# A change to a kernel

A Trainium2 kernel in Tile. Each change is traced through the code before it is run; then its result is given, and at the end why.

## The inputs

From the reference program:

~~~python
D_MODEL = 1024
BATCH = 1
SEQ = 256
DEPTH = 2
HEAD_DIM = 64
RWKV_HEADS = 8
RWKV_DIM = RWKV_HEADS * HEAD_DIM
DECAY_LORA = 64
ICLR_LORA = 64
GATE_LORA = 128
GA_Q_HEADS = 8
GA_KV_HEADS = 2
WA_Q_HEADS = 8
WA_KV_HEADS = 2
WINDOW = 128
BLOCK = 128
GRID_W = 64
ROPE_THETA = 10000.0
D_FF = 2816
N_BRANCH = 3
NORM_EPS = 1e-6
LNX_EPS = HEAD_DIM * 1e-5
NEG_INF = -1e30
RWKV_SPLITS = (RWKV_DIM, RWKV_DIM, RWKV_DIM, DECAY_LORA, DECAY_LORA, ICLR_LORA, ICLR_LORA, GATE_LORA)
RWKV_COLS = 3 * RWKV_DIM + 2 * DECAY_LORA + 2 * ICLR_LORA + GATE_LORA
GA_COLS = (GA_Q_HEADS + 2 * GA_KV_HEADS) * HEAD_DIM
WA_COLS = (WA_Q_HEADS + 2 * WA_KV_HEADS) * HEAD_DIM
GATE_COLS = N_BRANCH * D_MODEL
IN_COLS = RWKV_COLS + GA_COLS + WA_COLS + GATE_COLS
kernel_name = 'hybrid_rwkv7_axial_gqa_swa_macaron'
~~~

The reference program's inputs, by name, type and shape:

~~~text
x: float32 [1, 256, 1024]
ffn1_norm: float32 [2, 1024]
ffn1_w_up: float32 [2, 1024, 5632]
ffn1_w_down: float32 [2, 2816, 1024]
mix_norm: float32 [2, 1024]
w_in: float32 [2, 1024, 6528]
rwkv_mu: float32 [2, 1920]
rwkv_w0: float32 [2, 2, 512]
rwkv_w2: float32 [2, 2, 64, 512]
rwkv_a0: float32 [2, 2, 512]
rwkv_a2: float32 [2, 2, 64, 512]
rwkv_g2: float32 [2, 128, 512]
rwkv_k_k: float32 [2, 512]
rwkv_k_a: float32 [2, 512]
rwkv_r_k: float32 [2, 8, 64]
rwkv_lnx_g: float32 [2, 512]
rwkv_lnx_b: float32 [2, 512]
ga_q_norm: float32 [2, 64]
ga_k_norm: float32 [2, 64]
wa_sink: float32 [2, 8]
w_o_rwkv: float32 [2, 512, 1024]
w_o_ga: float32 [2, 512, 1024]
w_o_wa: float32 [2, 512, 1024]
w_out: float32 [2, 1024, 1024]
ffn2_norm: float32 [2, 1024]
ffn2_w_up: float32 [2, 1024, 5632]
ffn2_w_down: float32 [2, 2816, 1024]
final_norm: float32 [1024]
~~~

## The kernel

This version passes the check below. Parts that the changes do not touch are left out, as marked.

~~~python
from contextlib import ExitStack
import numpy as np
import concourse.bass as bass
import concourse.tile as tile
from concourse import mybir
F32 = mybir.dt.float32
F32R = mybir.dt.float32r
AF = mybir.ActivationFunctionType
ALU = mybir.AluOpType
AX = mybir.AxisListType
PSUM = bass.MemoryType.PSUM
D = 1024
S = 256
DFF = 2816
EPS = 1e-6
NRAW, NHI, NLO = 4, 4, 4
class Net:
    def __init__(self, ctx, tc, a, out):
        self.tc, self.nc, self.a, self.out = tc, tc.nc, a, out
        nc = tc.nc
        self.base = ctx.enter_context(tc.tile_pool(name="base", bufs=1))
        self.wp = ctx.enter_context(tc.tile_pool(name="wp", bufs=1))
        self.ps = ctx.enter_context(tc.tile_pool(name="ps", bufs=4, space=PSUM))
        b = self.base
        self.x = b.tile([128, 2, D], F32, name="x_res")
        self.hT = [b.tile([128, 8, S], F32R, name=f"hT{i}") for i in range(2)]
# ... lines 27 to 33 stand in the diff
            for j in range(2):
# ... lines 35 to 40 stand in the diff
        c = 0
        for s in srcs:
            shp = s.shape
            n = 1
            for d in shp[1:]:
                n *= d
            dst = raw[:, c:c + n]
            if len(shp) == 3:
                dst = dst.rearrange("p (k c) -> p k c", k=shp[1])
            nc.sync.dma_start(out=dst, in_=s)
            c += n
        hi = self.wp.tile([128, 1024], F32R, name="w_hi", tag="w_hi", bufs=NHI)
        lo = self.wp.tile([128, 1024], F32R, name="w_lo", tag="w_lo", bufs=NLO)
        nc.scalar.activation(hi[:, :c], raw[:, :c], AF.Copy)
# ... lines 55 to 61 stand in the diff
        mm(out, xh, wl, start=False, stop=False)
        mm(out, xl, wh, start=False, stop=stop)
    def acc(self, shape, name):
        return self.ps.tile(shape, F32, name=name, tag="acc", bufs=4)
    def bank(self, shape, name):
        return self.ps.tile(shape, F32, name=name, tag="aux", bufs=4)
    def split_T(self, src, n, dst, k0, ts, scale=1.0):
        nc = self.nc
        for j in range(0, n, 4):
# ... lines 71 to 77 stand in the diff
        nc = self.nc
        nc.scalar.activation(hi, pv, AF.Copy, scale=scale)
        if scale == 1.0:
            nc.vector.tensor_tensor(lo, pv, hi.bitcast(F32), ALU.subtract)
        else:
            nc.vector.scalar_tensor_tensor(lo, pv, scale, hi.bitcast(F32), ALU.mult, ALU.subtract)
    def gain(self, src, alloc):
        t = alloc()
        self.nc.sync.dma_start(out=t[:, 0:D], in_=src.unsqueeze(0).to_broadcast([128, D]))
        return t
    def normed(self, t, g):
        nc = self.nc
        h = g[:, D * (t + 1):D * (t + 2)]
        ss = self.wp.tile([128, 1], F32, name="ss", tag="ss", bufs=2)
        rs = self.wp.tile([128, 1], F32, name="rs", tag="rs", bufs=2)
        nc.scalar.activation(h, self.x[:, t, :], AF.Square, accum_out=ss)
        nc.gpsimd.tensor_scalar(ss, ss, 1.0 / D, EPS, ALU.mult, ALU.add)
# ... lines 95 to 97 left out
    def norm_T(self, t, g):
        self.split_T(self.normed(t, g), 8, self.hT, 0, slice(128 * t, 128 * t + 128))
    def store(self, t, g):
        self.nc.sync.dma_start(out=self.out[0, 128 * t:128 * t + 128, :], in_=self.normed(t, g))
    def follow(self, nxt, alloc):
        g = self.gain(nxt, alloc)
        last = len(nxt.shape) == 1 and nxt is self.a["final_norm"]
        return (lambda t: self.store(t, g)) if last else (lambda t: self.norm_T(t, g))
    def down(self, yT, w, nk, scale, then, tail=4):
        nc = self.nc
        acc = [[self.acc([128, 512], f"dn{t}{h}") for h in range(2)] for t in range(2)]
        held = []
        for k in range(nk):
            u = self.unit(w[128 * k:128 * k + 128, :])
            if k >= nk - tail:
                held.append((k, u))
                continue
            for t in range(2):
                for h in range(2):
                    self.mm3(acc[t][h], yT, k, slice(128 * t, 128 * t + 128), u, slice(512 * h, 512 * h + 512), k == 0, False)
        for t in range(2):
            for h in range(2):
                for k, u in held:
                    self.mm3(acc[t][h], yT, k, slice(128 * t, 128 * t + 128), u, slice(512 * h, 512 * h + 512), k == 0, k == nk - 1)
                xs = self.x[:, t, 512 * h:512 * h + 512]
                nc.vector.scalar_tensor_tensor(xs, acc[t][h], scale, xs, ALU.mult, ALU.add)
            then(t)
    def ffn(self, l, which, nxt, head=None, then=None):
        nc, a, tc = self.nc, self.a, self.tc
        wu, wd = a[f"{which}_w_up"][l], a[f"{which}_w_down"][l]
        with tc.tile_pool(name="ffn", bufs=1) as fp:
# ... lines 129 to 135 left out
            for g in range(6):
# ... lines 137 to 139 left out
                def one(kind, first):
                    res = [self.acc([128, 512], f"up{kind}{t}") for t in range(2)]
                    units = []
                    for kp in range(4):
                        rows = slice(256 * kp, 256 * kp + 256)
                        if kind < 2:
                            c0 = DFF * kind + 512 * g
                            u = self.unit(wu[rows, c0:c0 + 512].rearrange("(k p) c -> p k c", p=128))
                        else:
                            u = self.unit(*[wu[256 * kp + 128 * kk:256 * kp + 128 * kk + 128, :].rearrange("p (two c) -> p two c", two=2)[:, :, 2560:] for kk in range(2)])
                        units.append(u)
                        if not first:
                            for kk in range(2):
                                for t in range(2):
                                    k = 2 * kp + kk
                                    self.mm3(res[t], self.hT, k, slice(128 * t, 128 * t + 128), u, slice(512 * kk, 512 * kk + 512), k == 0, k == 7)
                    if first:
                        for t in range(2):
                            for k in range(8):
                                self.mm3(res[t], self.hT, k, slice(128 * t, 128 * t + 128), units[k // 2], slice(512 * (k % 2), 512 * (k % 2) + 512), k == 0, k == 7)
                    return res
                if g < 5:
                    gate = one(0, g == 0)
                    up = one(1, False)
                    gs, us = slice(0, 512), slice(0, 512)
                else:
                    gate = up = one(2, False)
                    gs, us = slice(0, 256), slice(256, 512)
                for t in range(2):
                    sg, av = sgv[0][(2 * g + t) % 3], sgv[1][(2 * g + t) % 3]
                    nc.scalar.activation(sg[:, :ng], gate[t][:, gs], AF.Silu)
# ... lines 171 to 176 stand in the diff
QKV0, GATE0 = 1920, 3456
def load_consts(n):
    nc, a, b = n.nc, n.a, n.base
    n.mask = b.tile([128, 128], F32, name="mask")
    n.eye2 = b.tile([128, 64], F32, name="eye2")
    n.bones = b.tile([128, 128], F32, name="bones")
    hl = b.tile([128, 4], F32, name="hsel")
    n.hsel, n.lane = hl[:, 0:2], hl[:, 2:4]
# ... lines 185 to 187 left out
class Mixer:
    def __init__(self, n, l, mp):
        self.n, self.l, self.mp, self.nc, self.a = n, l, mp, n.nc, n.a
        for x in ("w2", "a2", "g2", "par", "c1", "c2", "wa0h", "kah", "ka1"):
            setattr(self, x, getattr(n, x))
    def t(self, shape, name, tag=None, bufs=1, dt=F32):
        return self.mp.tile(shape, dt, name=name, tag=tag or name, bufs=bufs)
    @staticmethod
    def load_params(n, l):
        nc, a, b = n.nc, n.a, n.base
        if l == 0:
            n.w2, n.a2, n.g2 = (b.tile([128, 512], F32, name=x) for x in ("w2", "a2", "g2"))
            n.par = b.tile([128, R_N], F32, name="par")
# ... lines 201 to 203 left out
        prow = n.wp.tile([128, 1024], F32, name="prow", tag="w_raw", bufs=NRAW)[:R_N, :128]
        r = 0
        for nm, k in PARTS:
            src = a[nm][l]
            if len(src.shape) == 2:
                src = src.rearrange("h c -> (h c)")
            nc.scalar.dma_start(out=prow[r:r + k, :], in_=src.rearrange("(n p) -> n p", p=128))
            r += k
        nc.scalar.dma_start(out=n.w2, in_=a["rwkv_w2"][l].rearrange("d j c -> (d j) c"))
# ... lines 213 to 219 stand in the diff
        v(n.c1, par[:, 0:15], -1.0, 1.0, ALU.mult, ALU.add)
        v(n.c2, par[:, 0:15], 0.5, None, ALU.mult)
        v(n.wa0h, par[:, 15:31], 0.5, None, ALU.mult)
        v(n.kah, par[:, R_KA:R_KA + 4], 0.5, None, ALU.mult)
        v(n.ka1, par[:, R_KA:R_KA + 4], -0.5, 1.0, ALU.mult, ALU.add)
    def proj(self, c0, first=False, lo=None):
        n, w = self.n, self.a["w_in"][self.l]
        res = [n.acc([128, 512], f"pj{t}") for t in range(2)]
        units = []
        for kp in range(4):
            u = n.unit(w[256 * kp:256 * kp + 256, c0:c0 + 512].rearrange("(k p) c -> p k c", p=128), lo_engine=lo)
            units.append(u)
            if not first:
                for kk in range(2):
                    for t in range(2):
                        k = 2 * kp + kk
                        n.mm3(res[t], n.hT, k, slice(128 * t, 128 * t + 128), u, slice(512 * kk, 512 * kk + 512), k == 0, k == 7)
        if first:
            for t in range(2):
                for k in range(8):
                    n.mm3(res[t], n.hT, k, slice(128 * t, 128 * t + 128), units[k // 2], slice(512 * (k % 2), 512 * (k % 2) + 512), k == 0, k == 7)
        return res
    def qkv(self):
        nc = self.nc
        att = self.t([128, 16 * 256], "att", tag="Z")
        self.qk = att[:, 0:3072].rearrange("p (t c) -> p t c", t=2)
        split = self.t([128, 8 * 256], "qkT", tag="merged", dt=F32R)
        self.kT = split[:, 0:1024].rearrange("p (i k s) -> p i k s", i=2, k=2)
# ... lines 248 to 251 left out
        self.P = [at2[:, 1664 + 512 * i:2176 + 512 * i].rearrange("p (t s) -> p t s", t=2) for i in range(4)]
# ... lines 253 to 258 left out
        self.PT = [at3[:, 704 + 512 * i:1216 + 512 * i].rearrange("p (t s) -> p t s", t=2) for i in range(2)]
        self.sq = at3[:, 704:1344]
        self.rope.append(at3[:, 1728:1984].rearrange("p (i t c) -> p i t c", i=2, t=2))
# ... lines 262 to 277 left out
        for i in range(3):
            r = self.proj(QKV0 + 512 * i, first=(i == 0))
            for t in range(2):
                nc.scalar.activation(self.qk[:, t, 512 * i:512 * i + 512], r[t], AF.Copy)
    def attention(self, kind):
        nc, n = self.nc, self.n
        V = nc.vector
        o = 768 * kind
        qk = self.qk
        if kind == 0:
            ss = self.sm[:, 0:20].rearrange("p (t h) -> p t h", t=2)
            rs = self.sm[:, 20:40].rearrange("p (t h) -> p t h", t=2)
            for t in range(2):
                nc.scalar.activation(self.sq, qk[:, t, 0:640], AF.Square)
                V.tensor_reduce(ss[:, t], self.sq.rearrange("p (h c) -> p h c", c=64), AX.X, ALU.add)
            nc.gpsimd.tensor_scalar(self.sm[:, 0:20], self.sm[:, 0:20], 1.0 / 64, EPS, ALU.mult, ALU.add)
            nc.gpsimd.tensor_tensor(self.sm[:, 20:40], self.sm[:, 0:20], n.mhalf[:, 0:1].to_broadcast([128, 20]), ALU.pow)
        for t in range(2):
            x = qk[:, t, o:o + 640]
# ... lines 297 to 307 left out
            for h0, h1, C, Sn in secs:
                m = h1 - h0
                for r in range(nr):
                    for h in range(2):
                        dst = slice(32 * r + f * h, 32 * r + f * h + f)
                        src = slice(32 * r + f * (1 - h), 32 * r + f * (1 - h) + f)
                        V.tensor_tensor(t2h[:, h0:h1, dst], xh[:, h0:h1, src], Sn[:, dst].unsqueeze(1).to_broadcast([128, m, f]), ALU.mult)
            V.tensor_tensor(xh[:, 8:10, :], xh[:, 8:10, :], secs[-1][2].unsqueeze(1).to_broadcast([128, 2, 64]), ALU.mult)
            V.tensor_tensor(x[:, 512:640], x[:, 512:640], self.t2[:, 512:640], ALU.add)
            V.tensor_tensor(x[:, 0:512], t1, self.t2[:, 0:512], ALU.add)
            if kind == 0:
                V.tensor_tensor(xh, xh, rs[:, t].unsqueeze(2).to_broadcast([128, 10, 64]), ALU.mult)
# ... lines 320 to 326 stand in the diff
            nc.scalar.activation(self.kT[E[0], 0, kv, :], src, AF.Copy)
            nc.scalar.activation(self.kT[E[1], 0, kv, :], src, AF.Copy)
            for i in range(2):
                V.tensor_tensor(self.kT[E[i], 1, kv, :], src, self.kT[E[0], 0, kv, :].bitcast(F32), ALU.subtract)
        yT = [self.t([128, 4, S], f"yT{i}", tag=f"yT{i}", bufs=2, dt=F32R) for i in range(2)]
        self.yT[kind] = yT
        sm = self.sm
# ... lines 334 to 340 stand in the diff
                nc.scalar.activation(q[ep, e, :], p[ep, :256], AF.Copy)
                V.tensor_tensor(q[eo, e, :], p[ep, :256], q[ep, e, :].bitcast(F32), ALU.subtract)
        def soft(h):
            pr, e, kv = h // 2, h % 2, h // 4
            sc = n.bank([128, 2, 256], "sc")
# ... lines 346 to 352 stand in the diff
            c = 40 + 8 * (h % 4)
            mx, nm, den = sm[:, c:c + 2], sm[:, c + 2:c + 4], sm[:, c + 4:c + 6]
            V.tensor_reduce(mx, sc, AX.X, ALU.max)
            if kind == 1:
                V.scalar_tensor_tensor(nm, mx, 0.125, self.sink[:, h:h + 1].to_broadcast([128, 2]), ALU.mult, ALU.max)
# ... lines 358 to 360 left out
            P = self.P[h % 4]
            for t in range(2):
                nc.scalar.activation(P[:, t, :], sc[:, t, :], AF.Exp, scale=0.125, bias=nm[:, t:t + 1], accum_out=den[:, t:t + 1])
            if kind == 1:
                es = sm[:, c + 6:c + 8]
                nc.scalar.activation(es, nm, AF.Exp, bias=self.sink[:, h:h + 1])
                V.tensor_tensor(den, den, es, ALU.add)
            V.reciprocal(den, den)
            for t in range(2):
                V.tensor_scalar(P[:, t, :], P[:, t, :], den[:, t:t + 1], None, ALU.mult)
        def pv(pr):
            kv = pr // 2
            for e in range(2):
                P = self.P[(2 * pr + e) % 4]
# ... lines 375 to 386 stand in the diff
        soft(1)
        for pr in range(4):
            if pr < 3:
                qsplit(pr + 1)
                soft(2 * pr + 2)
                yield
                soft(2 * pr + 3)
            pv(pr)
            yield
    def rwkv_begin(self):
        nc, n, w = self.nc, self.n, self.a["w_in"][self.l]
        self.RKV = self.t([128, 3, 4, S], "RKV")
        self.LG = self.t([128, 3, S], "LG")
        scr = self.t([128, 520], "projpad", tag="gth", bufs=2)
        pad = [scr[:, 260 * i:260 * i + 258] for i in range(2)]
        scr2 = self.t([128, 512], "projsum", tag="kas", bufs=2)
# ... lines 403 to 407 left out
    def rwkv_proj(self, g):
        nc, n, w = self.nc, self.n, self.a["w_in"][self.l]
        if True:
            nch = 3 if g == 3 else 4
            wd = 128 * nch
            acc = [n.acc([128, 512], f"rk{j}") for j in range(nch)]
            units = []
            for kp in range(4):
                u = n.unit(w[256 * kp:256 * kp + 256, 512 * g:512 * g + wd].rearrange("(k p) c -> p k c", p=128))
                units.append(u)
            for kp in range(4):
                for j in range(nch):
# ... lines 420 to 426 stand in the diff
                        mm(o, wl, n.hT[0][:, k, :], start=False, stop=(k == 7))
            for j in range(nch):
                ch = 4 * g + j
                dst = self.LG[:, j, :] if g == 3 else self.RKV[:, g, j, :]
                i = self.npad = self.npad + 1
                p = self.pads[i % 2]
                nc.scalar.activation(p[:, 1:257], acc[j][:, :S], AF.Copy)
                nc.scalar.activation(dst, acc[j][:, :S], AF.Copy, scale=self.c1[:, ch:ch + 1])
                tt = self.shts[i % 2]
                nc.gpsimd.tensor_tensor(tt, p[:, 0:256], p[:, 2:258], ALU.add)
                nc.vector.scalar_tensor_tensor(dst, tt, self.c2[:, ch:ch + 1], dst, ALU.mult, ALU.add)
    def lora_act(self):
        nc = self.nc
        nc.scalar.activation(self.LG[:, 0, :], self.LG[:, 0, :], AF.Tanh)
        nc.scalar.activation(self.LG[:, 2, :], self.LG[:, 2, :], AF.Tanh, scale=0.5)
        nc.vector.tensor_scalar(self.LG[:, 2, :], self.LG[:, 2, :], 0.5, 0.5, ALU.mult, ALU.add)
    def head_rsqrt(self, sq, npair, mul, add, floor, nm):
        nc, n = self.nc, self.n
        sp = n.bank([128, 512], "hs")
# ... lines 446 to 452 stand in the diff
        rb = nm.rearrange("p (h c) -> p h c", c=64)
        nc.scalar.activation(rb, ss[:, :2 * W].unsqueeze(2).to_broadcast([128, 2 * W, 64]), AF.Copy)
        banks = []
        for p0 in range(0, npair, 2):
# ... lines 457 to 463 stand in the diff
        nc = self.nc
        self.kkh = self.t([128, 4, S], "kkh")
        scr = self.t([128, 2048], "kkscr", tag="bk8")
        sq = scr[:, 0:1024].rearrange("p (a s) -> p a s", a=4)
        for p in range(4):
            nc.scalar.activation(self.kkh[:, p, :], self.RKV[:, 1, p, :], AF.Copy, scale=self.par[:, R_KK + p:R_KK + p + 1])
        nc.scalar.activation(sq, self.kkh, AF.Square)
        banks = self.head_rsqrt(sq, 4, 1.0, 1e-24, True, scr[:, 1024:2048])
# ... lines 472 to 474 left out
    def prep(self, hf):
        nc, n = self.nc, self.n
        V = nc.vector
        ps = slice(2 * hf, 2 * hf + 2)
        r, k = (self.RKV[:, i, ps, :] for i in range(2))
        for d in range(2):
            def R(x):
                return (x if d == 0 else x[:, :, ::-1]).rearrange("p a (c t) -> p a c t", c=4)
            ds = slice(64 * d, 64 * d + 64)
            wp, ap = n.bank([128, 2, S], "lw"), n.bank([128, 2, S], "la")
            sw = self.t([128, 2, 4, 65], "sw")
            th = self.t([128, 2, S], "tha")
            nc.gpsimd.memset(sw[:, :, :, 0:1], 0.0)
# ... lines 488 to 495 stand in the diff
            V.tensor_scalar(sw[:, :, :, 1:65], sw[:, :, :, 1:65], 1.0, None, ALU.add)
            flat = sw.rearrange("p a c t -> p (a c t)")
            cs = flat
            V.tensor_tensor_scan(cs, n.scanm, flat, 0.0, ALU.mult, ALU.add)
            E1 = self.t([128, 2, 4, 65], "E1")
            Wi = self.t([128, 2, 4, 64], "Wi")
            nc.scalar.activation(E1.rearrange("p a c t -> p (a c t)"), cs, AF.Exp, scale=-0.5 * KAP)
            nc.scalar.activation(Wi, cs.rearrange("p (a c t) -> p a c t", a=2, c=4)[:, :, :, 1:65], AF.Exp, scale=0.5 * KAP)
            yield
            if d == 0:
                kk = self.kkh[:, ps, :]
                self.BK = self.t([128, 16, 2, 64], "BK", tag="bk8")
                self.ARV = self.t([128, 16, 3, 64], "ARV")
                self.kas = self.t([128, 2, S], "kas", bufs=2)
                self.Wc = self.t([128, 2, 2, 4], "Wc", bufs=2)
            nc.gpsimd.tensor_copy(self.Wc[:, d], E1[:, :, :, 64])
            gs = slice(8 * d, 8 * d + 8)
            g4 = lambda x: x.rearrange("p (a c) t -> p a c t", a=2)
            V.tensor_tensor(g4(self.ARV[:, gs, 0, :]), R(r), E1[:, :, :, 1:65], ALU.mult)
            for e in range(2):
                eh = slice(64 * e, 64 * e + 64)
                V.scalar_tensor_tensor(g4(self.ARV[eh, gs, 1 + e, :]), R(kk)[eh], -2.0, E1[eh, :, :, 0:64], ALU.mult, ALU.mult)
            kd = self.t([128, 2, S], "kd")
            for pp in range(2):
                p = 2 * hf + pp
                V.tensor_scalar(kd[:, pp, :], th[:, pp, :], self.kah[:, p:p + 1], self.ka1[:, p:p + 1], ALU.mult, ALU.add)
            if d == 0:
                nc.gpsimd.tensor_copy(self.kas, kd)
            else:
                nc.gpsimd.tensor_tensor(self.kas, self.kas, kd[:, :, ::-1], ALU.add)
            kd4 = kd.rearrange("p a (c t) -> p a c t", c=4)
            th4 = th.rearrange("p a (c t) -> p a c t", c=4)
            V.tensor_tensor(kd4, R(k), kd4, ALU.mult)
            V.scalar_tensor_tensor(th4, th4, 1.0, Wi, ALU.add, ALU.mult)
            for e in range(2):
                eh = slice(64 * e, 64 * e + 64)
                V.tensor_tensor(g4(self.BK[eh, gs, e, :]), R(kk)[eh], th4[eh], ALU.mult)
                nc.gpsimd.tensor_tensor(g4(self.BK[eh, gs, 1 - e, :]), kd4[eh], Wi[eh], ALU.mult)
            yield
    def prep_v(self, hf):
        nc = self.nc
        v = self.RKV[:, 2, 2 * hf:2 * hf + 2, :]
        for d in range(2):
            x = (v if d == 0 else v[:, :, ::-1]).rearrange("p a (c t) -> p a c t", c=4)
            gs = slice(8 * d, 8 * d + 8)
            for e in range(2):
                eh = slice(64 * e, 64 * e + 64)
# ... lines 543 to 549 stand in the diff
        Z = self.t([128, 2, 16, 128], "Zt", tag="Z")
        E = [slice(0, 64), slice(64, 128)]
        for q in range(4):
            for e in range(2):
                b = n.bank([128, 4, 128], "Lp")
                for c in range(4):
                    g = 4 * q + c
                    mm(b[:, c, :], BK[E[e], g].rearrange("p a t -> p (a t)"), ARV[E[e], g, 0:2 + e:1 + e, :], start=True, stop=True)
# ... lines 558 to 574 stand in the diff
        for e in range(2):
            for b in range(2):
                p0 = 64 * e + 32 * b
                V.transpose(sol[p0:p0 + 32], LA[p0:p0 + 32, e, :, 32 * b:32 * b + 32].rearrange("p g (u t) -> p t u g", u=2))
        Df = scr[:, 512:768]
        Dm = Df.rearrange("p (t s) -> p t s", t=16)
        V.scalar_tensor_tensor(Dm, sol[:, :, 0:16], n.lane[:, 0:1], sol[:, :, 16:32], ALU.mult, ALU.add)
        stmp = scr[:, 768:832]
        for s in range(1, 15):
            m = 15 - s
# ... lines 585 to 591 stand in the diff
        TD = blk(2).rearrange("p (g t) -> p g t", g=16)
        V.transpose(TD.rearrange("p g (u t) -> p t u g", u=2), sol)
        Tn = self.t([128, 16, 32], "Tn", tag="kd")
        V.transpose(Tn, TD)
        Q = [(e, b, slice(64 * e + 32 * b, 64 * e + 32 * b + 32)) for b in range(2) for e in range(2)]
        Gt = blk(0).rearrange("p (g t) -> p g t", g=16)
        gp = n.bank([128, 16, 32], "gp")
        for g in range(16):
# ... lines 600 to 605 stand in the diff
                mm(tp[p, g, :], Gt[p, g, :], TD[p, g, :], start=True, stop=True)
        T2 = blk(3).rearrange("p (g t) -> p g t", g=16)
        V.scalar_tensor_tensor(T2, TD, 2.0, tp, ALU.mult, ALU.add)
        Tn = self.t([128, 16, 32], "Tn", tag="kd")
        V.transpose(Tn, T2)
# ... lines 611 to 616 stand in the diff
            for e in range(2):
# ... lines 618 to 630 stand in the diff
                for e in range(2):
# ... lines 632 to 637 stand in the diff
                for e in range(2):
                    mm(b[E[e], c, :], TT[E[e], 4 * q + c, :], Z[E[e], e, 4 * q + c, :], start=True, stop=True)
# ... lines 640 to 645 stand in the diff
                for e in range(2):
                    mm(b[E[e], c, :], Z[E[e], e, 4 * q + c, 64:128], LR[E[e], e, 4 * q + c, :], start=True, stop=True)
# ... lines 648 to 654 stand in the diff
            for e in range(2):
                for q in range(4):
                    g = 4 * q + c
                    mm(b[E[e], q, :], LR[:, e, g, 64:128], Z[:, e, g, 0:64], start=True, stop=(c == 0))
                    if c:
                        mm(b[E[e], q, :], ARV[E[e], g, 1, :], Ss[c][E[e], q, :], start=False, stop=True)
# ... lines 661 to 666 stand in the diff
            for e in range(2):
                for c in range(4):
                    for pp in range(2):
                        q = 2 * d + pp
                        g = 4 * q + c
                        o = b[E[e], pp, c, :]
                        mm(o, Z[:, e, g, 0:64], LR[:, e, g, 0:64], start=True, stop=(c == 0))
# ... lines 674 to 697 stand in the diff
            V.tensor_scalar(y[:, pp, :], y[:, pp, :], self.par[:, R_LG + p:R_LG + p + 1], self.par[:, R_LB + p:R_LB + p + 1], ALU.mult, ALU.add)
            V.scalar_tensor_tensor(bon[:, pp, :], r[:, pp, :], self.par[:, R_RK + p:R_RK + p + 1], k[:, pp, :], ALU.mult, ALU.mult)
        nc.gpsimd.tensor_tensor(bon, bon, kas, ALU.mult)
        bb = n.bank([128, 2, S], "bonp")
        gb = n.bank([128, 2, S], "gatep")
        for pp in range(2):
# ... lines 704 to 741 stand in the diff
        self.rwkv_begin()
        A, B, P = self.attention(0), self.attention(1), self.prep(0)
        self.rwkv_proj(3)
        go(A)
        self.lora_act()
        go(P)
        go(A, 1)
        self.rwkv_proj(1)
        go(A, 2)
        self.kk_norm()
        self.rwkv_proj(0)
        go(A, 2)
        go(B)
        go(P, 2)
        go(A, 9)
        self.rwkv_proj(2)
        go(B, 3)
        go(P)
        go(B, 9)
        go(P, 9)
# ... lines 762 to 781 stand in the diff
def consts():
    c = {}
    f = np.float32
    c["c_ident"] = np.eye(128, dtype=f)
    s, t = np.meshgrid(np.arange(64), np.arange(64), indexing="ij")
# ... lines 787 to 793 left out
    sc = np.ones((8, 65), f)
    sc[:, 0] = 0.0
    c["c_scan"] = np.tile(sc.reshape(1, 520), (128, 1))
    tok = np.arange(S)
    def tab(pos, dim):
        inv = (f(10000.0) ** (-np.arange(0, dim, 2, dtype=f) / f(dim))).astype(f)
        ang = pos.astype(f)[:, None] * inv[None, :]
        cs, sn = np.cos(ang).astype(f), np.sin(ang).astype(f)
        return np.concatenate([cs, cs], 1), np.concatenate([-sn, sn], 1)
# ... lines 803 to 810 left out
def network(tc, a, out):
    with ExitStack() as ctx:
# ... lines 813 to 815 left out
        for l in range(2):
            n.ffn(l, "ffn1", a["mix_norm"][l], head=a["ffn1_norm"][0] if l == 0 else None, then=lambda: Mixer.load_params(n, l))
            with tc.tile_pool(name="mix", bufs=1) as mp:
                Mixer(n, l, mp).run(a["ffn2_norm"][l])
            n.ffn(l, "ffn2", a["ffn1_norm"][1] if l == 0 else a["final_norm"])
_INS = ["x", "ffn1_norm", "ffn1_w_up", "ffn1_w_down", "mix_norm", "w_in", "rwkv_mu", "rwkv_w0", "rwkv_w2",
        "rwkv_a0", "rwkv_a2", "rwkv_g2", "rwkv_k_k", "rwkv_k_a", "rwkv_r_k", "rwkv_lnx_g", "rwkv_lnx_b",
        "ga_q_norm", "ga_k_norm", "wa_sink", "w_o_rwkv", "w_o_ga", "w_o_wa", "w_out",
        "ffn2_norm", "ffn2_w_up", "ffn2_w_down", "final_norm"]
def kernel(**inputs):
    import concourse.bacc as bacc
    from concourse.bass_utils import run_bass_kernel_spmd
# ... lines 828 to 839 left out
~~~

## The check

Each version is built for the chip and then run in the instruction-level simulator with its race detector on. The run must end, and the outputs must be finite and agree with the reference within bounds. A version can fail by a data race, a semaphore race, a deadlock, NaN or inf, wrong values, a read of memory that it has not written, or a refusal by the build. The simulator fills memory that was never written with NaN and refuses most reads of bytes that still belong to an earlier tile. Tile gives a tile its slot at its first write; tiles of one tag take their slots in the order in which the code first writes them, while other ready work may be reordered; a deadlock over slots is found when the kernel is built.

## Change 1, to the kernel above

~~~diff
--- before.py
+++ after.py
@@ -27,7 +27,7 @@
         self.ident = b.tile([128, 128], F32, name="ident")
         self.mhalf = b.tile([128, 16], F32, name="mhalf")
         nc.gpsimd.memset(self.mhalf, -0.5)
-        self.first = True
+        self.pin = False
     def load_x(self):
         nc, a = self.nc, self.a
         for t in range(2):
@@ -35,6 +35,14 @@
                 nc.sync.dma_start(out=self.x[:, t, 512 * j:512 * j + 512],
                                   in_=a["x"][0, 128 * t:128 * t + 128, 512 * j:512 * j + 512])
         nc.sync.dma_start(out=self.ident, in_=a["c_ident"])
+    def mm(self, *a, **k):
+        return self.kept(self.nc.tensor.matmul(*a, **k))
+    def tr(self, *a, **k):
+        return self.kept(self.nc.tensor.transpose(*a, **k))
+    def kept(self, i):
+        if self.pin:
+            self.tc.keep_in_program_order(i)
+        return i
     def unit(self, *srcs, lo_engine=None):
         nc = self.nc
         raw = self.wp.tile([128, 1024], F32, name="w_raw", tag="w_raw", bufs=NRAW)
@@ -55,7 +63,7 @@
         (lo_engine or nc.vector).tensor_tensor(lo[:, :c], raw[:, :c], hi[:, :c].bitcast(F32), ALU.subtract)
         return hi, lo
     def mm3(self, out, xT, k, ts, wu, ws, start, stop):
-        mm = self.nc.tensor.matmul
+        mm = self.mm
         xh, xl = xT[0][:, k, ts], xT[1][:, k, ts]
         wh, wl = wu[0][:, ws], wu[1][:, ws]
         mm(out, xh, wh, start=start, stop=False)
@@ -71,7 +79,7 @@
             m = min(4, n - j)
             p = self.bank([128, 512], "tp")
             for i in range(m):
-                nc.tensor.transpose(p[:, 128 * i:128 * i + 128], src[:, 128 * (j + i):128 * (j + i) + 128], self.ident)
+                self.tr(p[:, 128 * i:128 * i + 128], src[:, 128 * (j + i):128 * (j + i) + 128], self.ident)
             pv = p[:, :128 * m].rearrange("p (k t) -> p k t", k=m)
             self.split(pv, dst[0][:, k0 + j:k0 + j + m, ts], dst[1][:, k0 + j:k0 + j + m, ts], scale)
     def split(self, pv, hi, lo, scale=1.0):
@@ -171,6 +179,9 @@
                     nc.vector.tensor_tensor(av[:, :ng], sg[:, :ng], up[t][:, us], ALU.mult)
                     self.split_T(av, ng // 128, aT, 4 * g, slice(128 * t, 128 * t + 128))
             self.down(aT, wd, 22, 0.5, self.follow(nxt, alloc))
+LOPAT = [0]
+CAP = 32
+FILL = {'L0': 0.5, 'L1': 0.5, 'T0': 0.5, 'T1': 0.5, 'inv0': 3, 'inv1': 3, 'g10': 1, 'g11': 1, 'g20': 1, 'g21': 1, 'g30': 0.5, 'g31': 0.5, 'tt0': 0.5, 'tt1': 0.5, 'lv0': 0.5, 'lv1': 0.5, 'tx0': 0.5, 'tx1': 0.5, 'rm0': 0.5, 'rm1': 0.5, 'st0': 0.5, 'st1': 0.5, 'pr0': 1, 'pv0': 1, 'p1_0': 1, 'p2_0': 1, 'p3_0': 1}
 KAP = float(np.exp(-0.5))
 R_MU, R_W0, R_A0, R_KK, R_KA, R_RK, R_LG, R_LB, R_N = 0, 15, 23, 31, 35, 39, 43, 47, 51
 PARTS = [("rwkv_mu", 15), ("rwkv_w0", 8), ("rwkv_a0", 8), ("rwkv_k_k", 4), ("rwkv_k_a", 4), ("rwkv_r_k", 4), ("rwkv_lnx_g", 4), ("rwkv_lnx_b", 4)]
@@ -213,7 +224,7 @@
         nc.scalar.dma_start(out=n.a2, in_=a["rwkv_a2"][l].rearrange("d j c -> (d j) c"))
         nc.scalar.dma_start(out=n.g2, in_=a["rwkv_g2"][l])
         pp = n.bank([128, 512], "parp")
-        nc.tensor.transpose(pp[:, :R_N], prow, n.ident[:R_N, :R_N])
+        n.tr(pp[:, :R_N], prow, n.ident[:R_N, :R_N])
         par = n.par
         nc.vector.tensor_copy(par, pp[:, :R_N])
         v = nc.gpsimd.tensor_scalar
@@ -320,7 +331,7 @@
         yield
         p = n.bank([128, 512], "kTp")
         for t in range(2):
-            nc.tensor.transpose(p[:, 128 * t:128 * t + 128], qk[:, t, o + 512:o + 640], n.ident)
+            n.tr(p[:, 128 * t:128 * t + 128], qk[:, t, o + 512:o + 640], n.ident)
         for kv in range(2):
             E = [slice(64 * kv, 64 * kv + 64), slice(64 - 64 * kv, 128 - 64 * kv)]
             src = p[E[0], :256]
@@ -334,7 +345,7 @@
         def qsplit(pr):
             p = n.bank([128, 512], "qTp")
             for t in range(2):
-                nc.tensor.transpose(p[:, 128 * t:128 * t + 128], qk[:, t, o + 128 * pr:o + 128 * pr + 128], n.ident)
+                n.tr(p[:, 128 * t:128 * t + 128], qk[:, t, o + 128 * pr:o + 128 * pr + 128], n.ident)
             q = self.qT[pr % 2]
             for e in range(2):
                 ep, eo = slice(64 * e, 64 * e + 64), slice(64 - 64 * e, 128 - 64 * e)
@@ -346,7 +357,7 @@
             q = self.qT[pr % 2]
             for t in range(2):
                 for i in range(2):
-                    nc.tensor.matmul(sc[:, t, :], q[:, e, 128 * t:128 * t + 128], self.kT[:, i, kv, :], start=(i == 0), stop=(i == 1))
+                    n.mm(sc[:, t, :], q[:, e, 128 * t:128 * t + 128], self.kT[:, i, kv, :], start=(i == 0), stop=(i == 1))
             if kind == 1:
                 mid = sc.rearrange("p t s -> p (t s)")[:, 128:384]
                 V.tensor_tensor(mid, mid, self.wam, ALU.add)
@@ -375,12 +386,12 @@
                 pt = n.bank([128, 2, 256], "ptp")
                 for t in range(2):
                     for kt in range(2):
-                        nc.tensor.transpose(pt[:, kt, 128 * t:128 * t + 128], P[:, t, 128 * kt:128 * kt + 128], n.ident)
+                        n.tr(pt[:, kt, 128 * t:128 * t + 128], P[:, t, 128 * kt:128 * kt + 128], n.ident)
                 nc.scalar.activation(self.PT[e], pt, AF.Copy)
             yp = n.bank([128, 512], "yp")
             for kt in range(2):
                 for e in range(2):
-                    nc.tensor.matmul(yp[64 * e:64 * e + 64, :256], qk[:, kt, o + 640 + 64 * kv:o + 704 + 64 * kv], self.PT[e][:, kt, :], start=(kt == 0), stop=(kt == 1))
+                    n.mm(yp[64 * e:64 * e + 64, :256], qk[:, kt, o + 640 + 64 * kv:o + 704 + 64 * kv], self.PT[e][:, kt, :], start=(kt == 0), stop=(kt == 1))
             n.split(yp[:, :256], yT[0][:, pr, :], yT[1][:, pr, :])
         qsplit(0)
         soft(0)
@@ -420,7 +431,7 @@
                     for kk in range(2):
                         k = 2 * kp + kk
                         wh, wl = (x[:, wd * kk + 128 * j:wd * kk + 128 * j + 128] for x in units[kp])
-                        mm = nc.tensor.matmul
+                        mm = n.mm
                         o = acc[j][:, :S]
                         mm(o, wh, n.hT[0][:, k, :], start=(k == 0), stop=False)
                         mm(o, wh, n.hT[1][:, k, :], start=False, stop=False)
@@ -446,7 +457,7 @@
         W = 2 * npair
         for t in range(2):
             for p in range(npair):
-                nc.tensor.matmul(sp[:, W * t + 2 * p:W * t + 2 * p + 2], sq[:, p, 128 * t:128 * t + 128], n.hsel, start=True, stop=True)
+                n.mm(sp[:, W * t + 2 * p:W * t + 2 * p + 2], sq[:, p, 128 * t:128 * t + 128], n.hsel, start=True, stop=True)
         ss = self.t([128, 16], "hss", bufs=2)
         nc.vector.tensor_scalar(ss[:, :2 * W], sp[:, :2 * W], mul, add, ALU.mult, ALU.max if floor else ALU.add)
         nc.gpsimd.tensor_tensor(ss[:, :2 * W], ss[:, :2 * W], n.mhalf[:, :2 * W], ALU.pow)
@@ -457,7 +468,7 @@
             b = n.bank([128, 2, S], "hb")
             for p in range(2):
                 for t in range(2):
-                    nc.tensor.transpose(b[:, p, 128 * t:128 * t + 128], rb[:, W * t + 2 * (p0 + p):W * t + 2 * (p0 + p) + 2, :].rearrange("p e c -> p (e c)"), n.ident)
+                    n.tr(b[:, p, 128 * t:128 * t + 128], rb[:, W * t + 2 * (p0 + p):W * t + 2 * (p0 + p) + 2, :].rearrange("p e c -> p (e c)"), n.ident)
             banks.append(b)
         return banks
     def kk_norm(self):
@@ -488,8 +499,8 @@
             for pp in range(2):
                 p = 2 * hf + pp
                 cs = slice(128 * p, 128 * p + 128)
-                nc.tensor.matmul(wp[:, pp, :], self.w2[ds, cs], self.LG[ds, 0, :], start=True, stop=True)
-                nc.tensor.matmul(ap[:, pp, :], self.a2[ds, cs], self.LG[ds, 1, :], start=True, stop=True)
+                n.mm(wp[:, pp, :], self.w2[ds, cs], self.LG[ds, 0, :], start=True, stop=True)
+                n.mm(ap[:, pp, :], self.a2[ds, cs], self.LG[ds, 1, :], start=True, stop=True)
                 rv = (lambda x: x) if d == 0 else (lambda x: x[:, ::-1])
                 nc.scalar.activation(sw[:, pp, :, 1:65], rv(wp[:, pp, :]).rearrange("p (c t) -> p c t", c=4), AF.Tanh, scale=0.5, bias=self.wa0h[:, 4 * d + p:4 * d + p + 1])
                 nc.scalar.activation(th[:, pp, :], rv(ap[:, pp, :]), AF.Tanh, scale=0.5, bias=self.wa0h[:, 8 + 4 * d + p:8 + 4 * d + p + 1])
@@ -543,7 +554,7 @@
                 nc.scalar.activation(self.ARV[eh, gs, 2 - e, :].rearrange("p (a c) t -> p a c t", a=2), x[eh], AF.Copy)
     def wkv(self, hf):
         nc, n = self.nc, self.n
-        V, mm = nc.vector, nc.tensor.matmul
+        V, mm = nc.vector, n.mm
         BK, ARV = self.BK, self.ARV
         LA = self.t([128, 2, 16, 64], "LAt", tag="LA")
         LR = self.t([128, 2, 16, 128], "LRt", tag="LR")
@@ -558,17 +569,18 @@
                 gs = slice(4 * q, 4 * q + 4)
                 V.tensor_tensor(LA[:, e, gs, :], b[:, :, 64:128], n.mask[:, 64:128].unsqueeze(1).to_broadcast([128, 4, 64]), ALU.mult)
                 V.tensor_tensor(LR[:, e, gs, 0:64], b[:, :, 0:64], n.mask[:, 0:64].unsqueeze(1).to_broadcast([128, 4, 64]), ALU.mult)
+            yield "L"
         for e in range(2):
             for i in range(2):
                 gs = slice(8 * i, 8 * i + 8)
                 b1, b2 = n.bank([128, 8, 64], "T1"), n.bank([128, 8, 64], "T2")
                 for g in range(8):
                     idn = n.ident[E[e], E[e]]
-                    nc.tensor.transpose(b1[:, g, :], BK[E[e], 8 * i + g].rearrange("p a t -> p (a t)"), idn)
-                    nc.tensor.transpose(b2[:, g, :], ARV[E[e], 8 * i + g, 1:3, :].rearrange("p a t -> p (a t)"), idn)
+                    n.tr(b1[:, g, :], BK[E[e], 8 * i + g].rearrange("p a t -> p (a t)"), idn)
+                    n.tr(b2[:, g, :], ARV[E[e], 8 * i + g, 1:3, :].rearrange("p a t -> p (a t)"), idn)
                 nc.scalar.activation(LR[:, e, gs, 64:128], b1, AF.Copy)
                 nc.scalar.activation(Z[:, e, gs, 0:64], b2, AF.Copy)
-        yield
+            yield "T"
         scr = self.t([128, 2048], "sol", tag="bk8")
         blk = lambda i: scr[:, 512 * i:512 * i + 512]
         sol = blk(0).rearrange("p (t s) -> p t s", t=16)
@@ -585,7 +597,7 @@
             tv = stmp[:, :m * s].rearrange("p (t c) -> p t c", t=m)
             V.tensor_tensor(tv, Dm[:, s + 1:16, s:s + 1].to_broadcast([128, m, s]), Dm[:, s:s + 1, 0:s].to_broadcast([128, m, s]), ALU.mult)
             V.tensor_tensor(Dm[:, s + 1:16, 0:s], Dm[:, s + 1:16, 0:s], tv, ALU.add)
-        yield
+        yield "inv"
         V.memset(Df[:, 0:256:17], 1.0)
         V.tensor_scalar(sol[:, :, 0:16], Dm, n.lane[:, 0:1], None, ALU.mult)
         V.tensor_scalar(sol[:, :, 16:32], Dm, n.lane[:, 1:2], None, ALU.mult)
@@ -600,6 +612,7 @@
             for e, b, p in Q:
                 mm(gp[p, g, :], LA[p, e, g, 32 * b:32 * b + 32], Tn[p, g, :], start=True, stop=True)
         V.tensor_tensor(Gt, gp, Tn, ALU.subtract)
+        yield "g1"
         tp = n.bank([128, 16, 32], "tp1")
         for g in range(16):
             for e, b, p in Q:
@@ -611,6 +624,7 @@
         TT = self.TT
         for e, b, p in Q:
             nc.scalar.activation(TT[p, :, 32 * b:32 * b + 32], T2[p], AF.Copy)
+        yield "g2"
         Gt = Tn
         gp = n.bank([128, 16, 32], "gp")
         for g in range(16):
@@ -618,13 +632,14 @@
                 mm(gp[64 * e + 32:64 * e + 64, g, :], LA[64 * e:64 * e + 32, e, g, 32:64], Tn[64 * e:64 * e + 32, g, :], start=True, stop=True)
         for e in range(2):
             nc.scalar.activation(Gt[64 * e + 32:64 * e + 64], gp[64 * e + 32:64 * e + 64], AF.Copy)
+        yield "g3"
         tp = n.bank([128, 16, 32], "tp2")
         for g in range(16):
             for e in range(2):
                 mm(tp[64 * e:64 * e + 32, g, :], Gt[64 * e + 32:64 * e + 64, g, :], T2[64 * e + 32:64 * e + 64, g, :], start=True, stop=True)
         for e in range(2):
             V.tensor_copy(TT[64 * e:64 * e + 32, :, 32:64], tp[64 * e:64 * e + 32])
-        yield
+        yield "tt"
         for i in range(2):
             b = n.bank([128, 8, 64], "lv")
             for g in range(8):
@@ -632,6 +647,7 @@
                     mm(b[E[e], g, :], LA[E[1 - e], e, 8 * i + g, :], Z[E[1 - e], e, 8 * i + g, 0:64], start=True, stop=True)
             for e in range(2):
                 (V.tensor_copy if e else nc.scalar.copy)(Z[E[e], e, 8 * i:8 * i + 8, 64:128], b[E[e]])
+        yield "lv"
         for q in range(4):
             b = n.bank([128, 4, 128], "tx")
             for c in range(4):
@@ -640,6 +656,7 @@
             for e in range(2):
                 dst = Z[E[e], e, 4 * q:4 * q + 4, :].rearrange("p c (h t) -> p c h t", h=2)[:, :, ::-1, :]
                 (V.tensor_copy if e else nc.scalar.copy)(dst, b[E[e]].rearrange("p c (h t) -> p c h t", h=2))
+            yield "tx"
         for q in range(4):
             b = n.bank([128, 4, 128], "rm")
             for c in range(4):
@@ -648,7 +665,7 @@
             gs = slice(4 * q, 4 * q + 4)
             V.tensor_tensor(ARV[:, gs, 0, :], ARV[:, gs, 0, :], b[:, :, 0:64], ALU.add)
             V.tensor_tensor(ARV[:, gs, 1, :], b[:, :, 64:128], n.eye2.unsqueeze(1).to_broadcast([128, 4, 64]), ALU.add)
-        yield
+            yield "rm"
         Ss = [None]
         for c in range(3):
             b = n.bank([128, 4, 64], "st")
@@ -661,6 +678,7 @@
             s = LA[:, 0, 4 * c:4 * c + 4, :]
             V.tensor_tensor(s, b[:, :, :], self.Wc.rearrange("p d a c -> p (d a) c")[:, :, c:c + 1].to_broadcast([128, 4, 64]), ALU.mult)
             Ss.append(s)
+            yield "st"
         yb = []
         for d in range(2):
             b = n.bank([128, 2, 4, 64], "y")
@@ -674,24 +692,27 @@
                         if c:
                             mm(o, Ss[c][E[e], q, :], ARV[E[e], g, 0, :], start=False, stop=True)
             yb.append(b.rearrange("p a c t -> p a (c t)"))
+            yield "y"
         self.pz = self.t([128, 4, 512], "pz", tag="Z")
         y = self.pz[:, 0].rearrange("p (a s) -> p a s", a=2)
         nc.scalar.activation(y, yb[1][:, :, ::-1], AF.Copy)
         V.tensor_tensor(y, y, yb[0], ALU.add)
         self.y = y
         yield
-    def post(self, hf, y, kas, yT):
+    def post(self, hf, y, kas, yT, fill):
         nc, n = self.nc, self.n
-        V, mm = nc.vector, nc.tensor.matmul
+        V, mm = nc.vector, n.mm
         ps = slice(2 * hf, 2 * hf + 2)
         r, k, v = (self.RKV[:, i, ps, :] for i in range(3))
         b = n.bank([128, 2, S], "mean")
         for pp in range(2):
             mm(b[:, pp, :], n.bones, y[:, pp, :], start=True, stop=True)
+        fill("p1")
         V.tensor_tensor(y, y, b, ALU.subtract)
         sq, bon = (self.pz[:, i].rearrange("p (a s) -> p a s", a=2) for i in (1, 2))
         nc.scalar.activation(sq, y, AF.Square)
         rb = self.head_rsqrt(sq, 2, 1.0 / 64, 64 * 1e-5, False, self.pz[:, 3])[0]
+        fill("p2")
         V.tensor_tensor(y, y, rb, ALU.mult)
         for pp in range(2):
             p = 2 * hf + pp
@@ -704,38 +725,56 @@
             p = 2 * hf + pp
             mm(bb[:, pp, :], n.bones, bon[:, pp, :], start=True, stop=True)
             mm(gb[:, pp, :], self.g2[:, 128 * p:128 * p + 128], self.LG[:, 2, :], start=True, stop=True)
+        fill("p3")
         V.scalar_tensor_tensor(bon, bb, 64.0, v, ALU.mult, ALU.mult)
         V.tensor_tensor(y, y, bon, ALU.add)
         V.tensor_tensor(y, y, gb, ALU.mult)
         n.split(y, yT[0][:, ps, :], yT[1][:, ps, :])
-    def branch(self, j, yT, wo, last=False):
+    def branch(self, j, yT, wo):
         nc, n = self.nc, self.n
-        w = self.a[wo][self.l]
+        w, wi = self.a[wo][self.l], self.a["w_in"][self.l]
         for h in range(2):
-            gt = self.proj(GATE0 + 1024 * j + 512 * h, lo=nc.gpsimd)
-            th = []
-            for t in range(2):
-                x = self.t([128, 520], "gth", bufs=2)[:, :512]
-                nc.scalar.activation(x, gt[t], AF.Tanh, scale=0.5)
-                th.append(x)
+            c0 = GATE0 + 1024 * j + 512 * h
+            gt = [n.acc([128, 512], f"gt{t}") for t in range(2)]
+            for kp in range(4):
+                u = n.unit(wi[256 * kp:256 * kp + 256, c0:c0 + 512].rearrange("(k p) c -> p k c", p=128), lo_engine=self.lo())
+                for kk in range(2):
+                    k = 2 * kp + kk
+                    for t in range(2):
+                        n.mm3(gt[t], n.hT, k, slice(128 * t, 128 * t + 128), u, slice(512 * kk, 512 * kk + 512), k == 0, k == 7)
+                if kp == 3:
+                    th = []
+                    for t in range(2):
+                        x = self.t([128, 520], "gth", bufs=2)[:, :512]
+                        nc.scalar.activation(x, gt[t], AF.Tanh, scale=0.5)
+                        th.append(x)
+                yield
             cs = slice(512 * h, 512 * h + 512)
-            units = [n.unit(w[256 * kp:256 * kp + 256, cs].rearrange("(k p) c -> p k c", p=128), lo_engine=nc.gpsimd) for kp in range(2)]
-            for t in range(2):
-                r = n.acc([128, 512], "wo")
-                for k in range(4):
-                    n.mm3(r, yT, k, slice(128 * t, 128 * t + 128), units[k // 2], slice(512 * (k % 2), 512 * (k % 2) + 512), k == 0, k == 3)
-                m = self.merged[:, t, cs]
-                if j == 1:
-                    nc.vector.scalar_tensor_tensor(m, th[t], 1.0, r, ALU.add, ALU.mult)
-                else:
-                    nc.vector.scalar_tensor_tensor(th[t], th[t], 1.0, r, ALU.add, ALU.mult)
-                    nc.gpsimd.tensor_tensor(m, m, th[t], ALU.add)
+            r = [n.acc([128, 512], f"wo{t}") for t in range(2)]
+            for kp in range(2):
+                u = n.unit(w[256 * kp:256 * kp + 256, cs].rearrange("(k p) c -> p k c", p=128), lo_engine=self.lo())
+                for t in range(2):
+                    for kk in range(2):
+                        k = 2 * kp + kk
+                        n.mm3(r[t], yT(), k, slice(128 * t, 128 * t + 128), u, slice(512 * kk, 512 * kk + 512), k == 0, k == 3)
+                    if kp == 1:
+                        m = self.merged[:, t, cs]
+                        if j == 1:
+                            nc.vector.scalar_tensor_tensor(m, th[t], 1.0, r[t], ALU.add, ALU.mult)
+                        else:
+                            nc.vector.scalar_tensor_tensor(th[t], th[t], 1.0, r[t], ALU.add, ALU.mult)
+                            nc.gpsimd.tensor_tensor(m, m, th[t], ALU.add)
+                yield
+    def lo(self):
+        self.nlo += 1
+        return self.nc.vector if LOPAT[self.nlo % len(LOPAT)] else self.nc.gpsimd
     def run(self, nxt):
         n, nc = self.n, self.nc
         self.yT = {}
         def go(g, k=1):
             for _ in range(k):
                 next(g, None)
+        n.pin = True
         self.qkv()
         self.TT = self.t([128, 16, 64], "TT")
         nc.gpsimd.memset(self.TT, 0.0)
@@ -762,20 +801,39 @@
         self.prep_v(0)
         self.merged = self.t([128, 2, D], "merged")
         ya = [self.t([128, 4, S], f"yT{i}", tag=f"yT{i}", bufs=2, dt=F32R) for i in range(2)]
-        W, P = self.wkv(0), self.prep(1)
-        go(W, 2)
-        go(P)
-        go(W, 9)
-        y0, kas0 = self.y, self.kas
-        go(P, 9)
-        self.prep_v(1)
-        self.post(0, y0, kas0, ya)
-        go(self.wkv(1), 9)
-        self.post(1, self.y, self.kas, ya)
         yb, yc = self.yT[0], self.yT[1]
-        self.branch(1, yb, "w_o_ga")
-        self.branch(2, yc, "w_o_wa")
-        self.branch(0, ya, "w_o_rwkv")
+        self.nlo = 0
+        def fillers():
+            for j, yT, wo in ((1, lambda: yb, "w_o_ga"), (2, lambda: yc, "w_o_wa"), (0, lambda: ya, "w_o_rwkv")):
+                yield from self.branch(j, yT, wo)
+        F = fillers()
+        state = [0.0, 0]
+        def fill(step, cap=CAP):
+            state[0] += FILL.get(step, 0.0)
+            while state[0] >= 1.0:
+                state[0] -= 1.0
+                if state[1] < cap:
+                    state[1] += 1
+                    next(F, None)
+        for hf in range(2):
+            W = self.wkv(hf)
+            if hf == 0:
+                P = self.prep(1)
+            for step in W:
+                if step == "inv" and hf == 0:
+                    go(P)
+                fill(f"{step}{hf}")
+            y, kas = self.y, self.kas
+            if hf == 0:
+                for _ in P:
+                    fill("pr0")
+                self.prep_v(1)
+                fill("pv0")
+            print("POST", hf, state)
+            self.post(hf, y, kas, ya, lambda k: fill(f"{k}_{hf}"))
+        for _ in F:
+            pass
+        n.pin = False
         for t in range(2):
             n.split_T(self.merged[:, t, :], 8, n.hT, 0, slice(128 * t, 128 * t + 128), 0.5)
         n.down(n.hT, self.a["w_out"][self.l], 8, 1.0, n.follow(nxt, lambda: self.t([128, 3 * D], "gh", tag="Z")))
~~~

### Trace

1. The hunks, in order.
- `Net`: `first` becomes `pin`. New `mm`, `tr` and `kept`; `kept` calls `keep_in_program_order` on PE instructions while `pin` is true.
- `mm3`, `split_T`, `load_params`, `attention`, `rwkv_proj`, `head_rsqrt`, `prep`: the same matmuls and transposes go through those wrappers. Operands are unchanged.
- New constants `LOPAT`, `CAP = 32` and `FILL`.
- `wkv`: named yields, many now inside loops. Tiles are unchanged (tags LA, LR, Z, bk8, kd, aux banks).
- `post`: gains `fill` calls after the mean, the rsqrt and the gate matmuls.
- `branch`: becomes a generator using four "acc" tiles per half (`gt`, `r`), two "gth" tiles, and w_raw/w_hi/w_lo units. It reads `yT()`.
- `run`: the branches become a generator `F`, advanced by `fill` between steps of `wkv`, `prep(1)` and `post`.

2. Can the pinned order wait on itself? With PE in program order, the cycle to look for is a tile whose slot is freed only by a reader later in the code. Tag by tag:
- acc (4): `gt0, gt1, r0, r1`, then the next `gt`. The old `gt` is last read by the Tanh, which comes earlier. Only the fillers use acc during this stretch.
- gth (2): two `th` per half, last read at `kp == 1` of that half, before the next pair. `projpad` finishes with `rwkv_proj(2)`.
- w_raw/w_hi/w_lo (4): each filler step makes one unit and consumes it in that step. `proj` with `first` and `rwkv_proj` hold four, then consume all four.
- merged (1): `qkT` is read by attention only, and `go(B, 9)` stands before the fillers.
No cycle arises here. The body of `keep_in_program_order` is not printed, so nothing is concluded about it.

3. yT0/yT1, `bufs=2`: attention 0 makes `yb`, attention 1 makes `yc`, and `ya` is the third tile of each tag. It needs the slot of `yb`. `ya` is first written by the `n.split` at the end of `post(0)`. The readers of `yb` are branch 1, which is filler calls 1 to 12. The number of calls made by then decides this, so a count is needed (step 5).

4. Do the moved generators read a replaced attribute? `wkv(0)` reads `self.Wc` at "st". `prep(1)` reassigns `self.Wc`, `self.BK`, `self.ARV` and `self.kas` only after its first yield. `if step == "inv" and hf == 0: go(P)` advances it exactly to that first yield, and the rest runs in `for _ in P` after `wkv(0)` is exhausted. `y, kas = self.y, self.kas` is taken before that loop. `pz(0)` (tag Z) is used by `post(0)` before `wkv(1)` makes its `Zt`. For aux banks, `post` holds mean, hs, hb, bonp and gatep in sequence, and each early one is read before the last two need slots. This closes.

5. Filler layout. One `branch` half has four gate steps (`for kp in range(4)` ending in `yield`) and two output steps, so 6 per half and 12 per branch. Calls 1–12 are branch j=1 (`yb`), 13–24 are j=2 (`yc`), and 25–36 are j=0 (`ya`). Within j=0, h=0: calls 25–28 are gate steps, call 29 is `kp=0` of the output (k = 0, 1), and call 30 is `kp=1` (k = 2, 3).

6. Calls made in hf=0. The yields of `wkv` are L×4, T×2, inv, g1, g2, g3, tt, lv, tx×4, rm×4, st×3, y×2 and a final None. Credits:
- L 2, T 1 and inv 3: running total 6.
- g1 1, g2 1, g3 0.5, tt 0.5, lv 0.5: 9.5.
- tx 2 and rm 2: 13.5.
- st 1.5: 15. "y0" and "None0" are absent from `FILL` and add 0.
- `prep` yields twice per d, four in all. One was taken at "inv", so "pr0" adds 3: 18.
- "pv0" adds 1: 19.
- `post(0)` adds p1_0, p2_0 and p3_0: 22.
So 22 calls stand before `ya` is first written. Call 12 is well before that, so the question of step 3 closes: `yb` has no reader left and `ya` can take its slot.

7. What does `post(0)` write? `n.split(y, yT[0][:, ps, :], yT[1][:, ps, :])` with `ps = slice(0, 2)`: chunks k = 0, 1 of both `ya` tiles. Chunks 2 and 3 are written only by `post(1)`, with `ps = slice(2, 4)`.

8. Calls in hf=1, starting at 22:
- L1 four times 0.5: calls 23, 24.
- T1 twice 0.5: call 25.
- inv1 adds 3: calls 26, 27, 28.
- g11 adds 1: call 29.
- g21 adds 1: call 30.
The guard is `if state[1] < cap` with `CAP = 32`, so neither 29 nor 30 is held back. Without the cap the total would have been 37.
Call 29 runs `n.mm3(r[t], yT(), k, ...)` with k = 0, 1: written by `post(0)`, so sound.
Call 30 runs the same line with `kp = 1`, k = 2, 3. It is emitted after the "g2" yield of `wkv(1)`, while `self.post(hf, ...)` for hf=1 comes only after the loop over `W` ends.

9. Could the lambda or the tracking of dependencies rescue that read? `lambda: ya` returns the same pair of tiles, made before the fillers; it delays the name lookup, not the data. Tile orders accesses as the code traces them, so a read traced before the write is a reader that the later write waits for. It does not become a consumer of `post(1)`. No other line writes `ya[:, 2:4, :]`.

10. Which bytes are there? `ya` has the shape [128, 4, S] of `yb` and takes its slot. At call 30 chunks 2 and 3 hold what attention 0 left in the earlier tile, never written under `ya`. The simulator refuses most reads of bytes that still belong to an earlier tile, so this likely ends as a refused read rather than as finite wrong sums. It occurs in layer 0.

11. Remaining places. `merged` is first written by j=1 (`if j == 1` writes `m`), before j=2 and j=0 add to it. `self.nlo = 0` precedes `self.lo()`, and `LOPAT = [0]` picks GpSimd on SBUF operands only, so the Trainium skill's bar on that engine touching PSUM is kept. The `print` is harmless. After the loop `for _ in F` runs the remaining four calls, with `ya` complete.

12. Weighing: no slot cycle shows in the printed code, and the rotations of `ya`, `th` and `acc` close. One fault is certain on every schedule, since it lies in the traced order: filler call 30, at step g2 of `wkv(1)`, reads k = 2, 3 of `ya` before `post(1)` writes them. The forecast is a read of unwritten bytes of `ya` that still belong to the earlier yT tile.

Verdict before the run: it reads memory that it has not written, or goes out of bounds (chance of passing: 4 in 100).

### Result

The version read memory that it had not written, or went out of bounds.

~~~text
RuntimeError: Attempt to read data for sbuf tensor yT0_2944 (id: 361) accessed memory that's potentially conflicting with
  - yT0_1975 (line 205, 
~~~

## Trying a fix

Step 8 found this: filler call 30 reads chunks 2 and 3 of `ya` before `post(1)`. The message's reader yT0_2944 is then `ya[0]`, and yT0_1975 the earlier tile in its slot, likely `yb[0]`. Line 205 is the `self.mp.tile` line; the message is cut there.

~~~diff
--- before.py
+++ after.py
@@ -181,5 +181,5 @@
             self.down(aT, wd, 22, 0.5, self.follow(nxt, alloc))
 LOPAT = [0]
-CAP = 32
+CAP = 29
 FILL = {'L0': 0.5, 'L1': 0.5, 'T0': 0.5, 'T1': 0.5, 'inv0': 3, 'inv1': 3, 'g10': 1, 'g11': 1, 'g20': 1, 'g21': 1, 'g30': 0.5, 'g31': 0.5, 'tt0': 0.5, 'tt1': 0.5, 'lv0': 0.5, 'lv1': 0.5, 'tx0': 0.5, 'tx1': 0.5, 'rm0': 0.5, 'rm1': 0.5, 'st0': 0.5, 'st1': 0.5, 'pr0': 1, 'pv0': 1, 'p1_0': 1, 'p2_0': 1, 'p3_0': 1}
 KAP = float(np.exp(-0.5))
~~~

Call 29 reads only chunks 0 and 1, written by `post(0)` after 22 calls. With the cap at 29, calls 30 to 36 run in `for _ in F`, after `post(1)`. Two `gt` or `r` pairs fill acc's four slots, and both `th` tiles wait longer, but no later acc or gth tile comes between. The remaining risk is a second fault hidden behind this read; a pass is likely. Chance of passing: 87 in 100.

The patched version passed the check.

The run confirms that the version with `CAP = 29` passes the check; the patched version was not run on a chip. The patch cures the fault: call 29 still runs inside `wkv(1)`, on chunks that `post(0)` wrote. It gives up calls 30 to 32 as fillers there, so the credits from "g21" on add none. That the older tile is `yb[0]` rests partly on left-out lines.

## Why change 1 failed

The rule that decides the case is Tile's: dependencies follow the traced order, so a read traced before the write does not wait for it. The check adds that most reads of bytes that still belong to an earlier tile are refused. Before the change `self.branch(0, ya, "w_o_rwkv")` stood after both `post` calls.

By the code a chip would be harmed too: the product would use `yb`'s old chunks (not run).

The trace in hindsight. The forecast before the first run was right. Step 8 decided it, resting on the counts of steps 5 to 7, and these hold when recounted. Step 2 left `keep_in_program_order` open because its body is not printed. The patched version keeps the same pinning, builds and passes, and the failing version also got past the build to the simulator, so the build found no slot deadlock in either order. The message agrees with step 10's earlier owner of the slot. The trace named no second fault, and the run of the patched version showed none.

To carry over. When a generator's work is spread over other steps by a credit count with a cap, count which call first reads each slice of a tile and check that its writer is traced before that call. A tile written in parts, as `ya` is by the two `post` calls, needs that count for each part.
